# A change to a kernel

A Trainium2 kernel in raw Bass. Each change is traced through the code before it is run; then its result is given, and at the end why.

## The inputs

From the reference program:

~~~python
D_MODEL = 1024
BATCH = 1
SEQ = 1024
DEPTH = 1
CHUNK = 64
S5_WIDTH = 512
S5_GROUP = 16
S5_GROUPS = S5_WIDTH // S5_GROUP
S5_STATE = 64
CONV_WIDTH = 512
CONV_K = 3
ATTN_HEADS = 8
HEAD_DIM = 64
ATTN_WIDTH = ATTN_HEADS * HEAD_DIM
Q_BLOCK = 128
N_BRANCH = 3
MIX_WIDTH = S5_WIDTH + CONV_WIDTH + ATTN_WIDTH
D_FF = 4 * D_MODEL
IN_WIDTH = S5_WIDTH + 3 * CONV_WIDTH + 3 * ATTN_WIDTH + ATTN_HEADS + N_BRANCH * D_MODEL
EPS = 1e-6
NEG_INF = -1e30
N_HEADS = 4
MIX_W = N_HEADS * HEAD_DIM
N_BRANCH_2 = 4
ATT_LEFT_CHUNKS = 8
ATT_BAND = (ATT_LEFT_CHUNKS + 1) * CHUNK
REL_MAX = 256
REL_SIZE = REL_MAX + CHUNK
NEG_BIG = -1e30
HG_BLOCK = 16
LOG_FLOOR = 1e-30
GM_BLOCK = 128
GM_GROUPS = N_HEADS
GM_GROUP_W = MIX_W // GM_GROUPS
CONV_W = 4
LRU_C = 8.0
FFN_HIDDEN = ((8 * D_MODEL // 3 + 255) // 256) * 256
IN_SIZES = [MIX_W] * 11 + [N_BRANCH_2 * D_MODEL]
IN_COLS = sum(IN_SIZES)
_first_inputs = second_inputs
_narrow_inputs = second_inputs
def setup_inputs(seed=0):
    out = dict(first_inputs(seed))
    for name, value in second_inputs(seed + 1).items():
        if name != "x":
            out[name + "_2"] = value
    return out
def setup_inputs(seed=0):
    import zlib
    import numpy as np
    out = dict(_drawn_inputs(seed))
    spreads = {}
    factors = {'b_gate': 8.0,
     's5_a_re': 8.0,
     's5_b_re': 3.307,
     's5_b_im': 3.329,
     's5_c_re': 3.293,
     's5_c_im': 3.295}
    for name, (base, spread) in spreads.items():
        noise = np.random.default_rng([zlib.crc32(name.encode()), seed]).standard_normal(out[name].shape)
        drawn = base * np.exp(spread * noise) if base else spread * noise
        out[name] = __import__('jax').numpy.asarray(drawn.astype(out[name].dtype))
    for name, factor in factors.items():
        out[name] = (out[name] * factor).astype(out[name].dtype)
    return out
~~~

## The kernel

This version passes the check below. Parts that the changes do not touch are left out, as marked.

~~~python
import math
from contextlib import ExitStack, contextmanager
import numpy as np
import concourse.bass as bass
from concourse import mybir
from concourse.alu_op_type import AluOpType as ALU
P = 128
L = 1024
D = 1024
KT = D // P
HALF = 512
HD = 64
# ... lines 13 to 15 left out
T = 8
CH = L // T
FOX_HEADS = 8
FF1 = 4096
# ... lines 20 to 22 left out
HID2 = 2816
# ... lines 24 to 35 left out
VEC_NAMES = (("g_pre_mix", 8), ("g_post_mix", 8), ("g_pre_mlp", 8), ("g_post_mlp", 8), ("b_gate", 24),
             ("conv_w", 12), ("a_re", 16), ("a_im", 16), ("log_dt", 16),
             ("norm_mix_pre", 8), ("norm_mix_post", 8), ("norm_ffn_pre", 8), ("norm_ffn_post", 8),
# ... lines 39 to 46 left out
class Lane:
    def __init__(self, engine, sem, start):
        self.engine, self.sem = engine, sem
# ... lines 50 to 54 left out
    def after(self, *marks):
        for m in marks:
            if m is not None:
                self.engine.wait_ge(m[0], m[1])
        return self.engine
    def then(self, *marks):
        return self.after((self.sem, self.n), *marks)
    def mark(self, instruction):
        instruction.then_inc(self.sem, self.unit)
        self.n = self.n + self.unit
        self.here += self.unit
        return (self.sem, self.n)
    def last(self):
        return (self.sem, self.n)
    def turn_ago(self, mark):
        return (self.sem, mark[1] - self.per)
class Count(Lane):
    def __init__(self, sem, unit=16):
        self.sem, self.unit = sem, unit
        COUNTERS.append(self)
        self.n = self.here = self.per = 0
@contextmanager
def loop(nc, turns, per):
    start = {c: c.n for c in per}
    fixed = {c: c.n for c in COUNTERS if c not in per}
    with nc.Fori(0, turns) as i:
# ... lines 81 to 84 left out
        assert all(c.n is fixed[c] for c in fixed), [c.sem.name for c in fixed if c.n is not fixed[c]]
# ... lines 86 to 91 left out
def _build(nc, ctx, t, out):
# ... lines 93 to 101 left out
    def sem(name):
        return ctx.enter_context(nc.semaphore(name))
    def scratch(name, shape):
        return nc.dram_tensor(name, shape, F32, kind="Internal").ap()
    proj1, proj2 = scratch("proj1", (N1, P, L)), scratch("proj2", (N2, P, L))
    mixed1 = scratch("mixed1", (12, P, L))
# ... lines 108 to 113 stand in the diff
    s5_u = scratch("s5_u", (4 * P, T, CH))
    V = Lane(nc.vector, sem("vector"), 1024)
    A = Lane(nc.scalar, sem("scalar"), 1024)
    G = Lane(nc.gpsimd, sem("gpsimd"), 1024)
    PE = Lane(nc.tensor, sem("tensor"), 1024)
    load = Count(sem("load"))
    store = Count(sem("store"))
    loads = [Count(sem(f"load{n}")) for n in range(2)]
    stores = [Count(sem(f"store{n}")) for n in range(2)]
    outs = [Count(sem(f"out{n}")) for n in range(2)]
    x_in_sem = [Count(sem(f"x_in{n}")) for n in range(KT)]
    u_in = [Count(sem(f"u_in{n}")) for n in range(4)]
    s5_in = Count(sem("s5_in"))
    dl_in = Count(sem("dl_in"))
    lru_in = Count(sem("lru_in"))
    hg_in = [Count(sem(f"hg_in{n}")) for n in range(2)]
    glu_in = [Count(sem(f"glu_in{n}")) for n in range(2)]
    qk_in = Count(sem("qk_in"))
    v_in = Count(sem("v_in"))
# ... lines 133 to 139 stand in the diff
    class Woven:
        def __init__(self, tiles, n_tiles, points):
            self.tiles, self.n_tiles, self.points = tiles, n_tiles, points
# ... lines 143 to 189 left out
    bank = [ctx.enter_context(nc.psum_tensor(f"bank{i}", [P, HALF], F32)) for i in (6, 7)]
    act_hi = sb(ctx, "act_hi", [P, KT, L], F32R)
    act_lo = sb(ctx, "act_lo", [P, KT, L], F32R)
# ... lines 193 to 198 left out
    G.mark(G.then().affine_select(out=ident[:], in_=ident[:], compare_op=ALU.not_equal, fill=1.0, base=0,
                                  pattern=[[-1, P]], channel_multiplier=1))
    G.mark(G.then().memset(causal[:], 0.0))
    G.mark(G.then().affine_select(out=causal[:], in_=causal[:], compare_op=ALU.is_ge, fill=-1e30, base=0,
                                  pattern=[[-1, P]], channel_multiplier=1))
# ... lines 204 to 211 left out
    def split_unit(b, slot, fills, pieces=1):
        nc.scalar.wait_ge(s_raw[slot], 16 * fills)
        nc.scalar.wait_ge(s_mm, b + 1)
        nc.scalar.copy(whi[:, slot, :], raw[:, slot, :]).then_inc(s_whi, 1)
# ... lines 216 to 230 left out
    def products(i, base, per_turn, n_out, tiles, rhs, evict, ahead=False, own=None):
        packed = n_out * tiles == 8 * per_turn
        for o in range(n_out):
            at = (used["blocks"] + o) % 2
            reads, out_pair = pair_read[at], pair[at]
            for k in range(tiles):
# ... lines 237 to 239 left out
                if w == 0:
                    if not ahead and (own is None or n // 8 + 1 < own):
                        split_unit(b + 1, 1 - slot, i * (per_turn // 2) + ((base + n // 8 + 1) // 2 + 1))
                    if own is None or n // 8 + 1 < own:
# ... lines 244 to 249 left out
                for n_pass, (wt, a) in enumerate(((w_hi, hi), (w_hi, lo), (w_lo, hi))):
                    for h in range(2):
                        last = nc.tensor.matmul(out_pair[:, h * HALF:(h + 1) * HALF], wt, a[:, h * HALF:(h + 1) * HALF],
# ... lines 253 to 280 left out
    pair_read = [Count(sem(f"pair_read{n}"), 1) for n in range(2)]
# ... lines 282 to 301 left out
    def spread_inv_sqrt(rstd, scale, mark, g=1, rows=False, between=None):
        t_ = tok[:, 0:L // P * g]
        if rows:
# ... lines 305 to 307 left out
            V.mark(V.then().reduce_sum(t_, r3, AX.X))
            V.mark(V.then().tensor_scalar(t_, t_, scale, EPS, ALU.mult, ALU.add))
        else:
            V.mark(V.after(mark).tensor_scalar(t_, wide[:, 0:L // P * g], scale, EPS, ALU.mult, ALU.add))
        a = A.mark(A.after(V.last()).activation(t_, t_, ACT.Sqrt))
        v = V.mark(V.after(a).reciprocal(t_, t_))
        if between:
            between()
        for h in range(2):
# ... lines 317 to 322 left out
            spread = A.mark(A.after(PE.mark(last)).copy(rstd[:, h * HALF:(h + 1) * HALF],
                                                        wide[:, h * HALF:(h + 1) * HALF]))
        return spread
    class TwoBlocks:
# ... lines 327 to 332 left out
        def tile(self, o, h, k):
            b = self.base + o
            slot, half = b % 2, slice(h * HALF, (h + 1) * HALF)
# ... lines 336 to 365 left out
        def evicted(self, o, h, evict):
            at = self.pairs[o]
            evict(o, slice(h * HALF, (h + 1) * HALF), pair[at][:, h * HALF:(h + 1) * HALF], self.ready[o, h],
# ... lines 369 to 375 left out
    def half_root(n, ps, scale, mark, rows=None):
        tk = tok[:, 4 * n:4 * n + 4]
        if rows is not None:
# ... lines 379 to 393 left out
    def bridge(tail, tail_evict, y, squares, x, x_ready, sq, gain, out_dram, next_gain, head=None, head_evict=None,
               last_square=None):
        halves = [slice(h * HALF, (h + 1) * HALF) for h in range(2)]
# ... lines 397 to 413 left out
        added, split, done = {}, {}, {0: [], 1: []}
        lag = (2, KT)
        def add(h, k):
            yk, half = y[:, k, halves[h]], halves[h]
# ... lines 418 to 424 stand in the diff
                SP.wait_ge(*added[h, k])
                stores[k % 2].mark(SP.dma_start(out_dram[k][:, half], yk))
                return
            V.mark(V.after(y_scale[h]).tensor_tensor(yk, yk, bank[h][:], ALU.mult))
            added[h, k] = V.mark(V.then(x_ready[k]).scalar_tensor_tensor(yk, yk, col(gain, k), x(k)[:, half],
                                                                        ALU.mult, ALU.add))
            if h:
                SP.wait_ge(*added[1, k])
                stores[k % 2].mark(SP.dma_start(out_dram[k], y[:, k, :]))
        def step(h, k):
# ... lines 435 to 437 left out
            if not next_gain:
                return
            g = col(next_gain, k)
            a = A.mark(A.after(added[h, k]).activation(act_hi[:, k, half], yk, ACT.Copy, scale=g))
            split[h, k] = V.mark(V.after(a).scalar_tensor_tensor(act_lo[:, k, half], yk, g,
                                                                 act_hi[:, k, half].bitcast(F32),
# ... lines 444 to 453 left out
        for k in range(KT):
            step(0, k)
            if k == (1 if next_gain else 0):
                if next_gain:
# ... lines 458 to 460 left out
            if k == 2:
                half_sums(bank[1][:], squares[:, halves[1]], True, False, summed)
                sums = half_sums(bank[1][:], last_square[0], False, True, last_square[1])
            if k == 3:
                root = half_root(1, bank[1][:], 1.0 / D, sums)
            if k == 5:
                y_scale[1] = half_spread(1, bank[1][:], root)
        if next_gain:
# ... lines 469 to 471 left out
        for k in range(KT):
            step(1, k)
            if next_gain and k == 0:
                root = half_root(2, sides[0], 1.0 / D, done[0][-1], rs[:, halves[0]])
            if next_gain and k == 2:
                spread = half_spread(2, sides[0], root)
            if next_gain and k == 3:
                rs_ready = A.mark(A.after(spread).copy(rs[:, halves[0]], sides[0]))
        if next_gain:
            V.after(rs_ready)
            head.evicted(0, 0, head_evict)
# ... lines 483 to 489 left out
            V.after(A.mark(A.after(spread).copy(rs[:, halves[1]], sides[1])))
            for o, h in ((0, 1), (1, 0), (1, 1)):
                head.evicted(o, h, head_evict)
# ... lines 493 to 516 left out
    def transposes(dst, src, n, width, src_mark, rows=P, free=None, between=None, after=None):
        done = free
        for j0 in range(0, n, 4):
# ... lines 520 to 523 left out
            for j in range(m):
                dst_j = bank[0][:, j * width:(j + 1) * width]
                if rows == P:
                    last = nc.tensor.transpose(dst_j, src(j0 + j), ident[:])
                else:
                    last = nc.tensor.matmul(dst_j, src(j0 + j), ident[0:rows, 0:rows], start=True, stop=True)
            ready = PE.mark(last)
            done = A.mark(A.after(ready).copy(dst[:, j0:j0 + m, :], bank[0][:, 0:m * width]
# ... lines 532 to 570 left out
    def attention(heads, tiles, src, rows, stored, mixed, row0, head_bias, add_bias, name, beside, first_queue=nc.sync):
# ... lines 572 to 728 left out
        loaded, diagonal, read, parts = {}, {}, {}, []
# ... lines 730 to 764 left out
    def s5(first_two, first_evicts, w, stored):
        RE, IM = 0, 1
        with ExitStack() as keep:
# ... lines 768 to 856 left out
            early = small()
            got = None
            with ExitStack() as at:
# ... lines 860 to 873 left out
                for k in range(KT):
# ... lines 875 to 884 left out
                    if k == KT - 1:
                        sums = [half_sums(bank[h][:], squares[:, halves[h]], True, True, added[k]) for h in range(2)]
# ... lines 887 to 1109 left out
            gated = {}
# ... lines 1111 to 1193 left out
    def hgrn(constants, stored):
# ... lines 1195 to 1197 left out
        with ExitStack() as at:
# ... lines 1199 to 1370 left out
            sigmoids, gated = silus(0)
            logs_done = decays(0, logs(0, sigmoids, gated))
            point(8)
            for i in range(2):
# ... lines 1375 to 1380 left out
                if i == 0:
                    sigmoids, gated = silus(1)
# ... lines 1383 to 1401 left out
    def gmlp(at, ops, x):
# ... lines 1403 to 1423 left out
        for k in range(2):
            a = A.mark(A.then().activation(sq[:, k, :], v[:, k, :], ACT.Square))
            sums = row_sums(sq[:, k, :], k, 2, a)
# ... lines 1427 to 1459 left out
        for mark in freed:
# ... lines 1461 to 1472 left out
        convolved, read = [], None
# ... lines 1474 to 1517 left out
    class Operands:
        def __init__(self, at, n_in, name):
            self.hi, self.lo = (sb(at, name + n, [P, n_in, L], F32R) for n in "hl")
# ... lines 1521 to 1526 left out
        def split_turned(self, n, at):
            src = self.hi[:, at, :].bitcast(F32).rearrange("p (j m) -> p m j", j=T)
# ... lines 1529 to 1531 left out
        def split(self, first, end):
            for n in range(first, end):
                hi, lo = self.hi[:, n, :], self.lo[:, n, :]
                a = A.mark(A.after(self.arrived[n]).copy(hi, lo.bitcast(F32)))
                self.ready[n] = V.mark(V.after(a).tensor_tensor(lo, lo.bitcast(F32), hi.bitcast(F32), ALU.subtract))
        def split_of(self, n, src, mark):
            a = A.mark(A.after(mark).copy(self.hi[:, n, :], src))
            self.ready[n] = V.mark(V.after(a).tensor_tensor(self.lo[:, n, :], src, self.hi[:, n, :].bitcast(F32),
                                                            ALU.subtract))
    def merge(ops, proj, gate_row, branches, gate_bias, gates, sums, parts, stored, rows_stored, late_splits):
        tiles = 12 // branches if branches == 3 else 2
        n_out = KT * branches
        fetched, opened, high = {}, {}, {}
# ... lines 1545 to 1549 left out
        def open_gate(o):
            g, br = gates[o % branches], o % branches
            bias = col(gate_bias, 8 * br + o // branches) if gate_bias else 0.0
            opened[o] = A.mark(A.after(fetched[o]).activation(g, g, ACT.Sigmoid, bias=bias))
# ... lines 1554 to 1558 left out
        def evict(i, o, psum, ready, read):
            block, br = o // branches, o % branches
            part, g, m = parts[br % 2], gates[br], sums[block % len(sums)]
            if o == (2 if branches == 4 else 0):
                V.after(*rows_stored())
            if br == 0:
                done = read(V.then(ready, opened[o]).tensor_tensor(m, g, psum[:], ALU.mult))
            else:
                free = (G.sem, G.n - (branches == 4 and br > 1))
                done = read(V.then(ready, opened[o], free).tensor_tensor(part, g, psum[:], ALU.mult))
# ... lines 1569 to 1576 left out
            if br == branches - 1:
                high[block] = A.mark(A.after(V.last()).copy(act_hi[:, block, :], m))
            later = len(sums) > 1
            if br == (0 if later else branches - 1) and block >= later or o == n_out - 1 and later:
                b = block - (later and br == 0)
                V.mark(V.after(high[b]).tensor_tensor(act_lo[:, b, :], sums[b % len(sums)], act_hi[:, b, :].bitcast(F32),
# ... lines 1583 to 1592 left out
    mixed_in = [Count(sem(f"mixed_in{n}")) for n in range(12)]
    gate_in = [Count(sem(f"gate_in{n}")) for n in range(4)]
    class Late:
        def __init__(self, at, name):
            self.sq, self.sq_r = twins(at, name + "q", [P, L])
            self.squares, self.squares_r = twins(at, name + "ss", [P, L])
            self.hh, self.hl = sb(at, name + "hh", [P, 8, L], F32R), sb(at, name + "hl", [P, 8, L], F32R)
            self.x, self.x_r = twins(at, name + "v", [P, 2, L])
            self.y, self.y_r = twins(at, name + "y", [P, KT, L])
        def square_row(self, h, n):
            return (self.x[:, 0, 0:HALF], self.x[:, 0, HALF:L], self.sq[:, 0:HALF])[h + n]
    def mix_out(late, x_dram, gain, out_dram, next_gain, head_evict):
        y, sq, squares = late.y, late.sq, late.squares
# ... lines 1606 to 1608 left out
        x_ready = [x_in_sem[k].mark(SP.dma_start(late.hl[:, k, :].bitcast(F32), x_dram[k])) for k in range(KT)]
# ... lines 1610 to 1616 left out
        def tail_evict(o, half, psum, ready, read):
            dst = y[:, 6 + o, half]
            a = read(A.after(ready).copy(dst, psum))
# ... lines 1620 to 1625 left out
        bridge(TwoBlocks(KT, act_rhs, split=True), tail_evict, y, squares, lambda k: late.hl[:, k, :].bitcast(F32), x_ready,
               late.square_row, gain, out_dram, next_gain, TwoBlocks(KT, act_rhs, called=True), head_evict, last_square)
    def hidden_out(late, hidden, o, index, mark):
        SP.wait_ge(*mark)
        return hid_out[o].mark(SP.dma_start(hidden[index], late.x[:, o, :]))
    def first_hidden(late, hidden, gated):
        x = late.x
        def relu2(o, half, psum, ready, read):
            v = read(V.after(ready).scalar_tensor_tensor(x[:, o, half], psum, 0.0, rs[:, half], ALU.max, ALU.mult))
            a = A.mark(A.after(v).activation(x[:, o, half], x[:, o, half], ACT.Square))
            if half.start:
                hidden_out(late, hidden, o, o, a)
        def swiglu(o, half, psum, ready, read):
            v = read(V.after(ready).tensor_tensor(x[:, o, half], psum, rs[:, half], ALU.mult))
            if o == 0:
                A.mark(A.after(v).activation(x[:, 0, half], x[:, 0, half], ACT.Silu))
            else:
                v = V.mark(V.after(v, A.last()).tensor_tensor(x[:, 1, half], x[:, 0, half], x[:, 1, half], ALU.mult))
# ... lines 1644 to 1650 stand in the diff
        pairs = pairs_in_all - 2
        base = used["units"]
        V.after(*(s.last() for s in stores))
        A.after(*(s.last() for s in stores))
        stored = {}
        def evict_relu2(i, o, psum, ready, read):
# ... lines 1657 to 1659 left out
            hidden_out(late, hidden, o, 2 + o, a)
        def evict_swiglu(i, o, psum, ready, read):
# ... lines 1662 to 1664 left out
            else:
                v = V.mark(V.after(v, A.last()).tensor_tensor(x[:, 1, :], x[:, 0, :], x[:, 1, :], ALU.mult))
                hidden_out(late, hidden, 1, 1, v)
        T2, T1, T4, T3 = range(4)
        roles = ((0, H0), (T3,), (T2,), (1, H0), (T1,), (T4,), (1, H1), (0, H1))
        def operand(of, r, k):
            if len(r) == 1:
                return of[:, 2 * r[0] + k // 2, k % 2 * HALF:(k % 2 + 1) * HALF]
            return of[:, 4 * r[0] + k, r[1]]
        def two_tiles(of, r, j, n):
            if len(r) == 1:
                return of[:, 2 * r[0] + j, 0:n * HALF].rearrange("p (m c) -> p m c", c=HALF)
            return of[:, 4 * r[0] + 2 * j:4 * r[0] + 2 * j + n, r[1]]
        def side(of, r):
            return (act_hi, act_lo)[of] if len(r) == 2 else (hh, hl)[of]
        t_src = {T1: lambda k: y[:, k, H1], T2: lambda k: y[:, k, H0],
                 T3: lambda k: y[:, k + 4, H1], T4: lambda k: y[:, k + 4, H0]}
        scaled_at, summed_at, b_ready = {}, {}, {}
        def scale_row(k):
            scaled_at[k] = A.mark(A.after(V.last()).activation(y[:, k, :], y[:, k, :], ACT.Copy, scale=col(act_gain, k)))
        def differences(k):
            y0, y1 = y[:, k, :], y[:, k + 4, :]
            summed_at[T3, k] = V.mark(V.after(scaled_at[k]).scalar_tensor_tensor(
                y1[:, H1], y1[:, H1], col(act_gain, k + 4), y0[:, H1], ALU.mult, ALU.subtract))
            summed_at[T1, k] = V.mark(nc.vector.tensor_tensor(y0[:, H1], y0[:, H1], y0[:, H0], ALU.subtract))
            summed_at[T2, k] = V.mark(V.then().tensor_tensor(y0[:, H0], y0[:, H0], y1[:, H1], ALU.add))
        def fourth(k):
            y0, y1 = y[:, k, :], y[:, k + 4, :]
            summed_at[T4, k] = V.mark(V.after(summed_at[T2, k]).scalar_tensor_tensor(
                y1[:, H0], y1[:, H0], col(act_gain, k + 4), y0[:, H0], ALU.mult, ALU.subtract))
        def t_high(i, k):
            return A.mark(A.after(summed_at[i, k]).copy(operand(hh, (i,), k), t_src[i](k)))
        def t_low(i, k, high):
            b_ready[i, k] = V.mark(V.after(high).tensor_tensor(operand(hl, (i,), k), t_src[i](k),
                                                               operand(hh, (i,), k).bitcast(F32), ALU.subtract))
        first = base + 2
        n_groups = len(groups)
        total = pairs + 4 * n_groups - 1
        last = total - 1
        first_m = [sum(groups[:g]) // 2 for g in range(n_groups)]
        a, b, c, d = (pair[at][:, half] for at in range(2) for half in (H0, H1))
        w_free, sums_of, high_of, weights, done = {}, {}, {}, {}, {}
        def group_of(q):
            return (q - pairs) // 4
        def tiles_of(q):
            return 4 if q < pairs else groups[group_of(q)] // 2
        def ring(q, p):
            w = tiles_of(q) * P
            if p > 2:
                slot, at = (first + (p > 4)) % 2, (p - 3) % 2 * HALF
                return whi[:, slot, at:at + w], wlo[:, slot, at:at + w]
            if q == 0 and p == 2:
                return late.y_r[:, 4, H1], late.y_r[:, 5, H1]
            if q == 0:
                row = (late.sq_r, late.squares_r)[p]
            elif q < pairs:
                row = late.y_r[:, (0, 1, 5)[p], :]
            elif p < 2:
                row = late.x_r[:, p, :]
            else:
                row = late.y_r[:, 5, :] if q == pairs else rs_r
            return row[:, 0:w], row[:, HALF:HALF + w]
        sum_at = {4: wide[:, H0], 2: wide[:, H1], 1: bank[0][:], 6: bank[1][:]}
        def place_free(q, p):
# ... lines 1729 to 1731 left out
                if p == 2:
                    return [b_ready[T3, 0], b_ready[T3, 1]]
                return [(s_mm, first + (1 if p < 5 else 2))]
# ... lines 1735 to 1741 stand in the diff
        def quarters(q):
            u, w = first + 2 * q, tiles_of(q) * P
            r0, r1 = raw[:, u % 2, :], raw[:, (u + 1) % 2, :]
# ... lines 1745 to 1749 left out
        def w_sum(q, p):
            a11, a12, a21, a22 = quarters(q)
            w = tiles_of(q) * P
            to, s1, s2 = (sum_at[n][:, 0:w] for n in (p, 4, 2))
            if p == 1:
                raw_here(nc.vector, q)
                m = V.then(*(() if q else bridge_done)).tensor_tensor(to, a11, a21, ALU.subtract)
            elif p == 4:
                m = V.then().tensor_tensor(to, a21, a22, ALU.add)
            elif p == 2:
                m = V.then().tensor_tensor(to, s1, a11, ALU.subtract)
            else:
                m = V.then(high_of[q, 2]).tensor_tensor(to, a12, s2, ALU.subtract)
            sums_of[q, p] = V.mark(m)
        def w_high(q, p):
# ... lines 1765 to 1768 left out
            src = {0: a11, 3: a12, 5: a22}[p] if p in (0, 3, 5) else sum_at[p][:, 0:tiles_of(q) * P]
            high_of[q, p] = A.mark(nc.scalar.copy(ring(q, p)[0], src))
# ... lines 1771 to 1809 left out
        second = products(0, base, 2, 2, KT, act_rhs, evict_swiglu if gated else evict_relu2, own=2)
# ... lines 1811 to 1813 left out
        high = {}
        for k in range(4):
            differences(k)
            high[T3, k] = t_high(T3, k)
        bridge_done = [PE.last(), G.last(), A.last()]
        for k in range(4):
            t_low(T3, k, high[T3, k])
# ... lines 1821 to 1828 left out
        for k in range(4):
            high[T2, k] = t_high(T2, k)
# ... lines 1831 to 1836 left out
        for k in range(4):
            high[T1, k] = t_high(T1, k)
# ... lines 1839 to 1841 left out
        for k in range(4):
            t_low(T2, k, high[T2, k])
        w_high(0, 4)
        w_low(0, 4)
        for k in range(4):
            t_low(T1, k, high[T1, k])
# ... lines 1848 to 1854 left out
        def fourth_sums():
            for k in range(4):
                fourth(k)
                high[T4, k] = t_high(T4, k)
                if k:
                    t_low(T4, k - 1, high[T4, k - 1])
                if k == 2:
                    w_high(1, 0)
                    w_low(1, 0)
            t_low(T4, 3, high[T4, 3])
            w_low(0, 6)
# ... lines 1866 to 1872 stand in the diff
            PE.after(weights[q, p])
            if p == 0:
                PE.after(a_read[q - 1] if q else entered[0])
# ... lines 1876 to 1885 left out
            r = roles[p]
            n = tiles_of(q)
            for k in range(n):
                if q == 0 and len(r) == 1:
# ... lines 1890 to 1895 stand in the diff
                    mm = nc.tensor.matmul(at, wt, act, start=k == 0 and n_pass == 0 and p < 2,
                                          stop=k == n - 1 and n_pass == 2, skip_group_check=True)
            if p in (4, 6):
# ... lines 1899 to 1902 left out
        def seeds(q, p):
            if p == 0:
                a_to_b[q] = A.mark(A.after(done[q, 0], b_read[q - 1] if q else entered[2]).copy(b, a))
            elif p == 2:
                b_to_c[q] = A.mark(A.after(done[q, 2], c_read[q - 1] if q else entered[1]).copy(c, b))
        def scaled_into(to, psum, part):
            if gated:
                return V.mark(nc.vector.tensor_tensor(to, psum, rs[:, part], ALU.mult))
            return V.mark(nc.vector.scalar_tensor_tensor(to, psum, 0.0, rs[:, part], ALU.max, ALU.mult))
        def out_row(q, o, n, row, mark):
            SP.wait_ge(*mark)
            stored[n] = row_store(q, o).mark(SP.dma_start(hidden[n], row))
        def rows_of(q):
            if gated:
                return y[:, 4, :] if q % 2 else sq[:], y[:, 2 + q % 2, :]
            return (sq[:], y[:, 4, :]) if q % 2 else (y[:, 2, :], y[:, 3, :])
        def row_store(q, o):
            return hid_out[q % 2 if gated else 2 * (q % 2) + o]
# ... lines 1921 to 1923 left out
        def inner(q, p):
            x0, x1 = rows_of(q)
            if p == 1:
                d_mid[q] = A.mark(A.after(done[q, 1], c_mid.get(q - 1), d_read.get(q - 1)).copy(t7, d))
            elif p == 2:
                b_read[q] = A.mark(nc.scalar.copy(tu, b))
            elif p == 3:
                V.after(done[q, 3], None if gated else row_store(q, 0).last())
                a_read[q] = scaled_into(x0[:, H0], a, H0)
            elif p == 4:
                V.after(done[q, 4], d_mid[q], row_store(q, 1).last())
                c_mid[q] = V.mark(nc.vector.tensor_tensor(x1[:, H1], t7, c, ALU.add))
            elif p == 5:
                V.after(done[q, 5], b_read[q], row_store(q, 1).last())
                d_read[q] = V.mark(nc.vector.tensor_tensor(x1[:, H0], tu, d, ALU.add))
            elif p == 6:
                V.after(done[q, 6])
                c_read[q] = scaled_into(x0[:, H1], c, H1)
                rs_read[0] = c_read[q]
                later[q, 0] = A.mark(A.after(c_read[q]).activation(x0, x0, ACT.Silu if gated else ACT.Square))
            if p == later_of_4_5(q):
                V.then()
                m = scaled_into(x1, x1, slice(0, L))
                if not gated:
                    later[q, 1] = A.mark(A.after(m).activation(x1, x1, ACT.Square))
# ... lines 1949 to 1951 left out
        def finish(q):
            x0, x1 = rows_of(q)
            if not gated:
                V.after(later[q, 0])
                half_sums_of(q + 2, x0, x1)
                return
            m = V.mark(V.after(later[q, 0]).tensor_tensor(x1, x0, x1, ALU.mult))
            out_row(q, 1, q + 2, x1, m)
            if q % 2:
# ... lines 1961 to 1989 stand in the diff
            def into(dst, psum, n, fresh):
                V.after(done[q, n])
                if fresh and g == 0:
                    return V.mark(nc.vector.tensor_copy(dst, psum))
                return V.mark(V.then().tensor_tensor(dst, dst, psum, ALU.add))
            if p == 1:
                if g == 0 and i == 1:
                    V.after(*(s.last() for s in hid_out))
                if g == 0 and i == 3:
                    V.after(hid_sum.last())
                d_mid[q] = into(r1[:, H1], d, 1, True)
            elif p == 2:
                V.after(b_to_c[q])
                b_read[q] = into(r1[:, H0], b, 2, True)
            elif p == 3:
                a_read[q] = into(r0[:, H0], a, 3, True)
            elif p == 4:
                c_mid[q] = into(r1[:, H1], c, 4, False)
            elif p == 5:
                d_read[q] = into(r1[:, H0], d, 5, False)
            elif p == 6:
                c_read[q] = into(r0[:, H1], c, 6, True)
                if g == n_groups - 1:
                    squared(r0, c_read[q])
            if p == later_of_4_5(q) and g == n_groups - 1:
                squared(r1, V.last())
        squared_at = []
        def squared(row, mark):
# ... lines 2018 to 2024 stand in the diff
            if len(r) == 1:
                SP.wait_ge(*sum_stored[m + count - 1])
                src = sums[m:m + count, :, r[0] // 2, r[0] % 2 * HALF:(r[0] % 2 + 1) * HALF]
            else:
                for t_ in range(2 * m + r[0], 2 * (m + count) + r[0], 2):
                    SP.wait_ge(*(stored[t_] if t_ in stored else first_stored[1 if gated else t_ % 2]))
                src = hidden.rearrange("(m s) p l -> m s p l", s=2)[m:m + count, r[0], :, r[1]]
            return src.rearrange("m p c -> p m c")
# ... lines 2033 to 2038 stand in the diff
                here[g, n, j] = hid_in[j][n].mark(SP.dma_start(to, src))
        def load_early(g, n):
            for j in range(2):
                SP.wait_ge(*(role_ready[g - 1, n, j] if g else done[0, 0]))
                to = two_tiles(waiting[n], roles[7], j, min(2, groups[g] // 2 - 2 * j)).bitcast(F32)
                src = role_source(g, n, j)
                here[g, n, j] = hid_in[j][n].mark(SP.dma_start(to, src))
        def split_role(g, n, mark=None):
            r, kt = roles[n], groups[g] // 2
            for j in range(2):
                count = min(2, kt - 2 * j)
                hi, lo = (two_tiles(side(of, r), r, j, count) for of in range(2))
                src = (two_tiles(waiting[n], roles[7], j, count) if n in waiting else lo).bitcast(F32)
                m = A.mark(A.after(here[g, n, j], mark).copy(hi, src))
                role_ready[g, n, j] = V.mark(V.after(m).tensor_tensor(lo, src, hi.bitcast(F32), ALU.subtract))
        x_ready = {}
        after = used["units"] + 2 * total
        next_group = {pairs - 1 + 4 * g: g for g in range(n_groups)}
        def period(q):
            first_two, third = [(q, 0), (q, 1)], [(q - 1, 6)] if q else []
# ... lines 2059 to 2065 stand in the diff
                product(n, p)
                seeds(n, p)
                if n in next_group and p not in waiting:
                    load_role(next_group[n], p, done[n, p])
                if (n, p) == (last, 6):
                    split_unit(after + 1, 1 - after % 2, (after + 1) // 2 + 1)
                (inner if n < pairs else outer)(n, p)
                if q == 0 and p == 2:
# ... lines 2074 to 2097 stand in the diff
                    else:
                        split_role(opened_last, 7)
                if q == pairs and p == 2:
# ... lines 2101 to 2106 left out
                elif n == last:
                    if len(roles[p]) == 1:
                        SP.wait_ge(*done[last, p])
                        for k in (2 * roles[p][0], 2 * roles[p][0] + 1):
                            x_ready[k] = x_in_sem[k].mark(SP.dma_start(hl[:, k, :].bitcast(F32), x_dram[k]))
                    if p == 4:
                        split_unit(after, after % 2, after // 2 + 1)
# ... lines 2114 to 2121 stand in the diff
        V.after(done[last, 6])
        kt = groups[-1] // 2
        def tail_rhs(o, k):
            row = k if k < kt else 4 + k - kt
            if o == 0:
                for n in ((0, 7) if k < kt else (3, 6)):
                    PE.after(role_ready[n_groups - 1, n, (row % 4) // 2])
            return act_hi[:, row, :], act_lo[:, row, :]
# ... lines 2130 to 2137 left out
        tail = TwoBlocks(2 * kt, tail_rhs, split=True, final=not next_gain)
        bridge(tail, tail_evict, y, squares, lambda k: hl[:, k, :].bitcast(F32), x_ready,
               late.square_row, gain, out_dram, next_gain,
               TwoBlocks(KT, act_rhs, called=True) if next_gain else None, head_evict, last_square)
# ... lines 2142 to 2211 left out
        advance(n, n)
        next(merging)
    with ExitStack() as at:
# ... lines 2215 to 2221 stand in the diff
        buf = sb(at, "p2", [P, 2, L])
        stored = {row: outs[row - AQ].last() for row in (AQ, AQ + 1)}
        rows = [AK, AV, AK + 1, AV + 1, *range(BQ, N2)]
# ... lines 2225 to 2227 left out
        with Woven(products(0, used["units"], 52, 52, KT, act_rhs, evict), 52 * KT, 1) as w:
            with ExitStack() as early:
                hgrn_const, constants_beside = hgrn_constants(early)
# ... lines 2231 to 2241 left out
            next(merging)
        advance(52, 52)
        next(merging)
# ... lines 2245 to 2251 stand in the diff
def _tiles(w):
    k, n = w.shape
    return w.reshape(k // P, P, n // P, P).transpose(2, 0, 1, 3)
# ... lines 2255 to 2259 left out
def _stream(x):
# ... lines 2261 to 2275 left out
    n = HID2 // P
# ... lines 2277 to 2283 left out
def _lay_out(x):
# ... lines 2285 to 2287 left out
    v = {
        "g_pre_mix": cols(x["g_pre_mix"]), "g_post_mix": cols(x["g_post_mix"]), "g_pre_mlp": cols(x["g_pre_mlp"]),
        "g_post_mlp": cols(x["g_post_mlp"]), "b_gate": cols(x["b_gate"]), "conv_w": cols(x["conv_w"]),
        "a_re": pairs(x["s5_a_re"]), "a_im": pairs(x["s5_a_im"]),
        "log_dt": np.repeat(x["s5_log_dt"].reshape(PAIRS, 2).T, S5_P, axis=0),
        "norm_mix_pre": cols(x["norm_mix_pre_2"]), "norm_mix_post": cols(x["norm_mix_post_2"]),
        "norm_ffn_pre": cols(x["norm_ffn_pre_2"]), "norm_ffn_post": cols(x["norm_ffn_post_2"]),
# ... lines 2295 to 2336 left out
~~~

## The check

Each version is built for the chip and then run in the instruction-level simulator with its race detector on. The run must end, and the outputs must be finite and agree with the reference within bounds. A version can fail by a data race, a semaphore race, a deadlock, NaN or inf, wrong values, a read of memory that it has not written, or a refusal by the build. The simulator fills memory that was never written with NaN and refuses most reads of bytes that still belong to an earlier tile. The race detector takes semaphore waits and drains, with what follows from them, as order. Queue order serves between TensorE's matmuls and transposes, except in the row-tile case below; on another engine it does not order a compute instruction's write after an earlier compute instruction's read, whatever the distance. It also counts as data races, when nothing orders them, two engines on one PSUM bank and 32-partition quadrant, reads included; two matmuls from different row tiles of one tiling mode into one bank and quadrant; and two Pool instructions in which different Q7 cores both read or both write the same 16 partitions, the cores being counted from each operand's start partition. A wait on an engine's compute instruction covers its earlier compute instructions. Most reads of SBUF or PSUM bytes last written under another tensor's name are refused, padding included.

## Change 1, to the kernel above

~~~diff
--- before.py
+++ after.py
@@ -108,6 +108,7 @@
     mixed2 = scratch("mixed2", (8, P, L))
     x0, x1, x2, x3 = (scratch(n, (KT, P, L)) for n in ("x0", "x1", "x2", "x3"))
     hidden1, hidden2 = scratch("hidden1", (FF1 // P, P, L)), scratch("hidden2", (HID2 // P, P, L))
+    splits1, splits2 = scratch("splits1", (FF1 // P // 2, P, 2, L)), scratch("splits2", (HID2 // P // 2, P, 2, L))
     sums1, sums2 = scratch("sums1", (FF1 // P // 2, P, 2, L)), scratch("sums2", (HID2 // P // 2, P, 2, L))
     fox_cum = scratch("fox_cum", (FOX_HEADS, L))
     fox_log = scratch("fox_log", (P, L * FOX_HEADS // P))
@@ -133,7 +134,7 @@
     x0_out = Count(sem("x0_out"))
     bias_load = [Count(sem(f"bias{n}")) for n in range(2)]
     hid_out = [Count(sem(f"hid_out{n}")) for n in range(4)]
-    hid_sum = Count(sem("hid_sum"))
+    hid_sum, hid_split = Count(sem("hid_sum")), Count(sem("hid_split"))
     hid_in = [[Count(sem(f"hid_in{m}{n}")) for n in range(KT)] for m in range(2)]
     SP = nc.sync
     background = []
@@ -418,7 +419,7 @@
             if not next_gain:
                 scaled = V.mark(V.after(y_scale[h], x_ready[k]).scalar_tensor_tensor(yk, yk, col(gain, k), bank[h][:],
                                                                                      ALU.mult, ALU.mult))
-                if k in (0, 2, 4, 6):
+                if k % 4 < 3:
                     added[h, k] = G.mark(G.after(scaled, x_ready[k]).tensor_tensor(yk, yk, x(k)[:, half], ALU.add))
                 else:
                     added[h, k] = V.mark(V.then().tensor_tensor(yk, yk, x(k)[:, half], ALU.add))
@@ -1644,7 +1645,7 @@
                 if half.start:
                     hidden_out(late, hidden, 1, 0, v)
         return swiglu if gated else relu2
-    def mlp(late, x_dram, gain, out_dram, next_gain, act_gain, hidden, sums, groups, gated, head_evict=None):
+    def mlp(late, x_dram, gain, out_dram, next_gain, act_gain, hidden, sums, splits, groups, gated, head_evict=None):
         sq, squares, hh, hl, x, y = late.sq, late.squares, late.hh, late.hl, late.x, late.y
         H0, H1 = slice(0, HALF), slice(HALF, L)
         pairs_in_all = sum(groups) if gated else sum(groups) // 2
@@ -1735,7 +1736,7 @@
             if q == 1 and p < 3:
                 return [b_ready[T2, 1], b_ready[T1, 1], b_ready[T4, 1], done[0, 2] if p == 2 else None]
             if q == pairs and p < 2:
-                return [x_read[0], done[q - 1, p]]
+                return [hid_split.last(), done[q - 1, p]]
             if q == pairs + 1 and p == 2:
                 return [rs_read[0], done[q - 1, 2]]
             return [done[q - 1, p]]
@@ -1866,7 +1867,7 @@
         entered = {0: pair_read[0].last(), 1: pair_read[1].last(), 2: pair_read[0].last()}
         a_to_b, b_to_c, a_read, c_mid, c_read, d_mid, d_read, b_read = ({} for _ in range(8))
         t7, tu = squares[:, H0], squares[:, H1]
-        x_read, rs_read = [None], [None]
+        sum_split, rs_read, x_r = [None], [None], late.x_r
         def product(q, p):
             at = (a, d, b, a, c, d, c)[p]
             hi, lo = ring(q, p)
@@ -1890,6 +1891,8 @@
                     PE.after(b_ready[r[0], k])
                 if q >= pairs and (q - pairs) % 4 == 0 and k % 2 == 0:
                     PE.after(role_ready[group_of(q), p, k // 2])
+                    if p in (4, 5) and split_ahead(group_of(q)):
+                        PE.after(role_ready[group_of(q), p, 1])
                 w_hi, w_lo = (w[:, k * P:(k + 1) * P] for w in (hi, lo))
                 b_hi, b_lo = operand(side(0, r), r, k), operand(side(1, r), r, k)
                 for n_pass, (wt, act) in enumerate(((w_hi, b_hi), (w_hi, b_lo), (w_lo, b_hi))):
@@ -1961,29 +1964,38 @@
                 V.then()
                 half_sums_of((q + 2) // 2, y[:, 2, :], x1)
         sum_stored = {}
+        split_stored = {}
+        def split_ahead(g):
+            return g < n_groups - 1
         def half_sums_of(m, even, odd):
             def to(i):
                 return y[:, 6 + i // 2, i % 2 * HALF:(i % 2 + 1) * HALF]
-            V.after(hid_sum.last())
+            V.after(hid_sum.last(), sum_split[0])
             V.mark(nc.vector.tensor_tensor(to(T3), odd[:, H1], even[:, H1], ALU.subtract))
             V.mark(nc.vector.tensor_tensor(to(T1), even[:, H1], even[:, H0], ALU.subtract))
             V.mark(V.then().tensor_tensor(to(T2), even[:, H0], to(T3), ALU.add))
             v = V.mark(V.then().tensor_tensor(to(T4), odd[:, H0], to(T2), ALU.subtract))
             SP.wait_ge(*v)
             sum_stored[m] = hid_sum.mark(SP.dma_start(sums[m], y[:, 6:8, :]))
-            return v
+            if m >= first_m[-1]:
+                return
+            src = y[:, 6:8, :].rearrange("p s c -> p (s c)")[:, HALF:3 * HALF]
+            high = A.mark(A.after(hid_split.last(), v, *first_stored).copy(x_r[:, 0, :], src))
+            low = V.mark(V.after(high).tensor_tensor(x_r[:, 1, :], src, x_r[:, 0, :].bitcast(F32), ALU.subtract))
+            sum_split[0] = low
+            SP.wait_ge(*low)
+            split_stored[m] = hid_split.mark(SP.dma_start(splits[m], x[:]))
         early = [0] if gated else [0, 1]
         first_stored = [s.last() for s in hid_out]
         early_in = {}
         def early_load(m):
             for s in first_stored:
                 SP.wait_ge(*s)
-            if x_read[0]:
-                SP.wait_ge(*x_read[0])
+            SP.wait_ge(*hid_split.last())
             early_in[m] = [hid_in[n][0].mark(SP.dma_start(x[:, n, :], hidden[2 * m + n])) for n in range(2)]
         def early_sums(m):
             V.after(*early_in[m])
-            x_read[0] = half_sums_of(m, x[:, 0, :], x[:, 1, :])
+            half_sums_of(m, x[:, 0, :], x[:, 1, :])
         def outer(q, p):
             g, i = group_of(q), (q - pairs) % 4
             r0, r1 = y[:, 2 * i, :], y[:, 2 * i + 1, :]
@@ -2018,7 +2030,7 @@
             m = A.mark(A.after(mark, *squared_at[-1:]).activation(sq[:], row, ACT.Square))
             squared_at.append(G.mark(G.after(m).tensor_tensor(squares[:], squares[:], sq[:], ALU.add)))
         here, role_ready = {}, {}
-        waiting = {4: act_hi, 5: act_lo}
+        waiting = {0: act_hi, 1: act_lo}
         def role_source(g, n, j):
             r, kt = roles[n], groups[g] // 2
             m, count = first_m[g] + 2 * j, min(2, kt - 2 * j)
@@ -2033,6 +2045,14 @@
         def load_role(g, n, *marks):
             for m in marks:
                 SP.wait_ge(*m)
+            if n in (4, 5) and split_ahead(g):
+                m, t_ = first_m[g], roles[n][0]
+                SP.wait_ge(*split_stored[m + 3])
+                for j, half in ((0, hh), (1, hl)):
+                    to = half[:, 2 * t_:2 * t_ + 2, :].rearrange("p s (m c) -> p (s m) c", c=HALF).bitcast(F32)
+                    src = splits[m:m + 4, :, j, (H0, H1)[n - 4]].rearrange("m p c -> p m c")
+                    role_ready[g, n, j] = hid_in[j][n].mark(SP.dma_start(to, src))
+                return
             for j in range(2):
                 to = two_tiles(side(1, roles[n]), roles[n], j, min(2, groups[g] // 2 - 2 * j)).bitcast(F32)
                 src = role_source(g, n, j)
@@ -2059,7 +2079,7 @@
             if q == last:
                 return [*first_two, *third, (q, 2), (q, 3), (q, 4), (q, 5), (q, 6)]
             return [*first_two, *third, (q, 2), (q, 3), *((q, p) for p in ((5, 4) if q else (4, 5)))]
-        split_late = {(0, 0): 2, (0, 1): 3, (-1, 6): 5, (0, 2): 4, (0, 5): 6}
+        split_late = {0: 2, 1: 3, 6: 5, 2: 4, 5: 6}
         for q in range(total):
             changing, opened, opened_last = (next_group.get(n) for n in (q, q - 1, q - 2))
             for n, p in period(q):
@@ -2074,24 +2094,24 @@
                     fourth_sums()
                 if q and p == 0:
                     w_low(q, 4)
-                    if q % 2 == 0 and q // 2 <= len(early):
-                        early_sums(early[q // 2 - 1])
                 if q and p == 6 and n < last:
                     w_high(q, 6)
                 if q and p == 2:
                     w_low(q, 6)
+                    if 2 <= q < 2 + len(early):
+                        early_sums(early[q - 2])
                     if q <= pairs and not gated:
                         rows_out(q - 1)
-                if changing is not None and p in (3, 5):
-                    split_role(changing, 0 if p == 3 else 1)
-                if opened is not None and (n - q, p) in split_late:
-                    split_role(opened, split_late[n - q, p], done[q - 1, 5])
+                if changing is not None and p in (1, 2):
+                    split_role(changing, p - 1, done[q, p - 1])
+                if opened is not None and p in split_late and not (p in (6, 2) and split_ahead(opened)):
+                    split_role(opened, split_late[p])
                 if 0 < q < pairs - 1 and p == 3:
                     finish(q - 1)
                 if p == 4 and 0 <= q - (pairs - (1 if gated else 0)) < 2:
                     finish(q - (1 if gated else 2))
                 if q + 2 in next_group and p in (0, 1):
-                    load_early(next_group[q + 2], 4 + p)
+                    load_early(next_group[q + 2], p)
                 if opened_last == n_groups - 1 and p in (0, 5):
                     if p == 0:
                         load_role(opened_last, 7, *(role_ready[opened_last, r, j] for r in waiting for j in range(2)))
@@ -2114,8 +2134,8 @@
                         fetch_unit(after + 2, after % 2)
             if q < last:
                 w_fetch(q + 1)
-            if q % 2 == 0 and q // 2 < len(early):
-                early_load(early[q // 2])
+            if 1 <= q < 1 + len(early):
+                early_load(early[q - 1])
         advance(2 * total, 2 * total)
         PE.after(a_read[last], b_read[last], c_read[last], d_read[last])
         A.after(done[last, 6])
@@ -2215,7 +2235,7 @@
         late = Late(at, "f1")
         SP.wait_ge(*x0_out.last())
         mix_out(late, x0, "g_post_mix", x1, "g_pre_mlp", first_hidden(late, hidden1, False))
-        mlp(late, x1, "g_post_mlp", x2, "norm_mix_pre", "g_pre_mlp", hidden1, sums1, (8, 8, 8, 8), False,
+        mlp(late, x1, "g_post_mlp", x2, "norm_mix_pre", "g_pre_mlp", hidden1, sums1, splits1, (8, 8, 8, 8), False,
             first_rows(proj2, AQ, late.x))
         barrier()
     with ExitStack() as at:
@@ -2245,7 +2265,7 @@
     with ExitStack() as at:
         late = Late(at, "f2")
         mix_out(late, x2, "norm_mix_post", x3, "norm_ffn_pre", first_hidden(late, hidden2, True))
-        mlp(late, x3, "norm_ffn_post", out, None, "norm_ffn_pre", hidden2, sums2, (8, 8, 6), True)
+        mlp(late, x3, "norm_ffn_post", out, None, "norm_ffn_pre", hidden2, sums2, splits2, (8, 8, 6), True)
     for s, n in ((0, (used["units"] + 2) // 2), (1, (used["units"] + 1) // 2)):
         SP.wait_ge(s_raw[s], 16 * n)
     barrier()
~~~

### Trace

1. The diff, hunk by hunk.
- New DRAM scratch `splits1` (16, P, 2, L) and `splits2` (11, P, 2, L).
- New DMA counter `hid_split`.
- `bridge.add`, final branch: GpSimd adds for `k % 4 < 3`.
- `mlp` gains the argument `splits`.
- `place_free`, `q == pairs and p < 2`: `hid_split.last()` replaces `x_read[0]`.
- `x_read` is removed; `sum_split` and `x_r = late.x_r` are added.
- `product`: an extra PE wait on `role_ready[g, p, 1]` for p in (4, 5).
- `half_sums_of`: ScalarE writes `x_r[:, 0, :]`, VectorE writes `x_r[:, 1, :]`, and `x[:]` is stored to `splits[m]`. `early_load` waits on `hid_split.last()`.
- `waiting` becomes roles 0 and 1.
- `load_role` for roles 4 and 5 loads `hh` and `hl` from `splits`.
- `split_late` is keyed by p. `early_sums`, `early_load` and `split_role` move, and `load_early` takes `p` instead of `4 + p`.
- The two callers pass `splits1` and `splits2`.

2. Counts. First MLP: groups (8,8,8,8), `pairs` = 16 − 2 = 14, `first_m` = [0,4,8,12], `next_group` = {13,17,21,25}, `early` = [0,1]. Second MLP: (8,8,6), `pairs` = 20, `first_m` = [0,4,8], `early` = [0]. Splits exist for m < 12 and m < 8, inside both shapes. `split_ahead` groups have kt = 4, which matches `splits[m:m + 4]`.

3. Columns. `to(i)` places T2, T1, T4, T3 at flattened columns 0, 512, 1024, 1536. `HALF:3 * HALF` is therefore T1 then T4. Role 4 is T1 and reads H0; role 5 is T4 and reads H1. The destination `half[:, 2 * t_:2 * t_ + 2, :]` viewed as four 512-wide tiles matches `operand`: row `2 * r[0] + k // 2`, half `k % 2`. j = 0 holds hi and goes to `hh`; j = 1 holds lo and goes to `hl`. The mapping is right.

4. Are PE's operands ordered? At k = 0 PE waits on `role_ready[g, p, 0]` and, by the new line, on `role_ready[g, p, 1]`. Both DMAs have then landed. The overwrite of `hh`/`hl` follows `done[n, p]` in `load_role`. For group 0, n = 13, p = 4 comes last in the period, after product (13, 4). Closed by that mark.

5. Are the keys of `split_stored` present? First MLP, group 0 needs key 3. `finish(q - 1)` at p == 3 gives m = q + 1, so m = 3 is traced at q = 2. Group 2 needs key 11, traced at q = 10. Second MLP: `half_sums_of((q + 2) // 2, ...)` for odd q, so m = 3 comes from `finish(5)` and m = 7 from `finish(13)`; both precede q = 19 and q = 23. Waiting on key m + 3 covers m..m+2 only if those stores come earlier on `hid_split`. Each store follows a ScalarE copy that waited on the previous `hid_split.last()`, so the stores are serial. Trace order in the first MLP is 0, 2, 3, 1, 4: `finish(0)` at (q=1, p=3) gives m = 2, before `early_sums(0)` at (2, 2). The order is thus 2, 0, 3, 1. Key 3 precedes the store of m = 1.

6. Follow that inversion. `load_role(0, 4)` waits on `split_stored[3]` and reads `splits[0:4]`, which includes m = 1, stored at q = 3. Is it ordered otherwise? SP has already passed `SP.wait_ge(*low)` for later m, up to q = 12. Each such `low` follows a `high` that waited on `hid_split.last()`, a value at or beyond the store of m = 1. The SP wait precedes the load on the same sequencer. The chain of waits closes it.

7. The sharing of `x` between early loads and splits, first MLP. Trace order:
- q = 1, p = 3: `finish(0)` splits m = 2 into `x_r` and stores it; `hid_split` target 16.
- End of q = 1: `early_load(0)` waits on `first_stored` and on `hid_split` ≥ 16, then loads `x[:, 0]` and `x[:, 1]`.
- q = 2, period order (2,0), (2,1), (1,6), (2,2), (2,3). At (2,2) `early_sums(0)` reads x on VectorE. `high` waits on `v`, which covers those reads. Store target 32.
- q = 2, p = 3: `finish(1)`, m = 3, `high` waits on 32; target 48.
- End of q = 2: `early_load(1)` waits on 48. At (3,2) `early_sums(1)` runs before `finish(2)` at (3,3).
No split falls between a load and its sums. In the second MLP, `early_load(0)` is at the end of q = 1, `early_sums(0)` at (2,2), and the first split from `finish(1)` at (2,3). The same order holds.

8. `y[:, 6:8, :]` reuse. The next sums wait on `hid_sum.last()` and on `sum_split[0]`, the `low` that followed ScalarE's read. For m ≥ `first_m[-1]` the older `low` remains and still covers the last split. `low` reads sums that VectorE wrote, through `high`, which waited on `v`. `first_stored` is assigned before any call.

9. Names. `x_r` and `x` are twins; the definition of `twins` is left out. The store reads `x[:]` after writes through `x_r`, and `low` reads `x_r`. The printed lines do not show whether these are one tensor name. The DMAs are F32 to F32, so no cast is asked of SP.

10. `place_free` at q = pairs. The ring writes `x_r[:, p, :]` after `hid_split.last()`. Late finishes give m = 14, 15 (first MLP) and m = 10 (second), which return before splitting. The last store covers all earlier readers of x, since it follows `v` and `low`. The counter is nonzero by then.

11. Staging area for `waiting`: `roles[7]` = (0, H1), rows 0..3, in `act_hi` for role 0 and `act_lo` for role 1. Role 7 is absent from the products p = 0..6. `load_early(g, p)` runs at q = 11, 15, 19, 23. It waits on `role_ready[g - 1, n, j]`, the VectorE read of the staging from `split_role` at q = 13 for g = 1; the key exists. For g = 0 it needs `stored` rows 0..7, long since traced. For g = 3 at q = 23 all rows are stored.

12. `split_role(changing, p - 1, done[q, p - 1])`. At q = 13, p = 1 splits role 0 after `done[13, 0]`, and p = 2 splits role 1 after `done[13, 1]`. Role 0 writes `act` rows 0..3 H0 and role 3 reads rows 4..7 H0, so they are disjoint. Role 1 writes `hh`/`hl` rows 6, 7, read only by p = 1. The p = 6 trip in that period matches neither value.

13. `split_late` without its mark. At q = 14: p0 splits role 2, p1 role 3, p5 role 6; (13,6) and p2 are the places of roles 5 and 4. Each `here` comes from `load_role`, which waited on `done[13, p]`. Role 6 is loaded at (13,6), before p5. Roles 5 and 4 are skipped when split ahead. In the last group they take the ordinary load and split; with kt = 3 the count for j = 1 is 1. Period q holds only one p = 6, so the new keys are unambiguous.

14. Role 7 of the last group: `load_role(..., 7, role_ready[g, r, j] for r in waiting)` writes the `act_lo` staging after role 1's split read it. `split_role(7)` writes the `act_hi` staging on ScalarE after `here`, which followed role 0's reads.

15. `hid_in[j][n]`: every increment is waited on, by ScalarE or PE, before the next DMA on that counter. `hid_in[n][0]` serves `early_load` at q = 1, 2 and `load_early` at q = 11; SP's waits on later VectorE marks lie between.

16. GpSimd adds in `bridge`. Consecutive Pool instructions on 128 partitions from partition 0 keep each core on its own 16 partitions. Operands are SBUF, and the store waits on `added[h, k]`.

17. Deadlock. New waits all name marks traced earlier, so no cycle forms in trace order.

18. Weighing. No fault follows from the printed lines. The riskiest new access is the load of `splits[0:4]` waiting only on `split_stored[3]`. It is closed by `SP.wait_ge(*low)` together with `A.after(hid_split.last(), v, ...)`. The twin naming and several left-out lines remain unseen. The forecast is a pass.

Verdict before the run: it passes the check (chance of passing: 77 in 100).

### Result

The version read memory that it had not written, or went out of bounds.

~~~text
RuntimeError: Attempt to read data for sbuf tensor f1v (id: 67) accessed memory that's potentially conflicting with
  - f1v_r (line 97, 
~~~

## Trying a fix

The message refuses a read of tensor f1v (id 67), named with f1v_r; line 97 belongs to f1v_r and its text is cut. `Late` makes both by `twins(at, name + "v", [P, 2, L])`: `late.x` is likely f1v and `late.x_r` f1v_r over the same bytes. In `half_sums_of`, `high` writes `x_r[:, 0, :]` and `low` writes `x_r[:, 1, :]`, 2 x 1024 columns; the added store then reads both rows as `x[:]`. The waits order the bytes, but their last writer has the other name. Step 9 left this open. The store has to read under the writer's name. `x_r[:].bitcast(F32)` keeps the rounded F32R writes that `high` and `low` need, and the same line serves the second MLP. `early_sums` reads `x` after a load written as `x`, so it needs no change.

~~~diff
--- before.py
+++ after.py
@@ -1985,5 +1985,5 @@
             sum_split[0] = low
             SP.wait_ge(*low)
-            split_stored[m] = hid_split.mark(SP.dma_start(splits[m], x[:]))
+            split_stored[m] = hid_split.mark(SP.dma_start(splits[m], x_r[:].bitcast(F32)))
         early = [0] if gated else [0, 1]
         first_stored = [s.last() for s in hid_out]
~~~

The store now reads the name that both writers used, with the same shape, bytes and count of 16, so no wait moves. The bitcast keeps source and destination F32, as the loads into `hl` do. The run stopped at likely the first such store, so the loads of `splits`, the moved role splits and the values are untested. The traced waits cover them; the left-out lines are the remaining risk. Chance of passing: 84 in 100.

The patched version passed the check.

The run confirms that reading under the writers' name satisfies the check, and that both MLPs then end with right values; the patched version was not run on a chip. If the two handles cover the same bytes, which is a guess at `twins`, left out, the patch only quiets the check: the store moves the same bytes under the same waits. It gives up no overlap and no part of the change. No other printed place needs mending.

## Why change 1 failed

The rule comes from the check's description: most reads of SBUF or PSUM bytes last written under another tensor's name are refused, whatever waits order them.

In the passing kernel the printed reads of `x`, such as those in `hidden_out` and `early_sums`, follow writes through `x`, and the rows that `ring` takes from `x_r` are read through `x_r`.

If the twins cover the same bytes, only the checker objects. This is not run on a chip.

The trace in hindsight. Step 9 reached the place: "The store reads `x[:]` after writes through `x_r`". It stopped at "The printed lines do not show whether these are one tensor name". Step 18 then said "No fault follows from the printed lines" and ranked another access as riskiest. It listed the twin naming among what remained unseen, yet it forecast a pass.

`twins` is left out, but the printed code pointed to two names. `Late` keeps two handles each for `sq`, `squares`, `x` and `y`, whereas a second dtype of one tensor, such as `hl`, is taken with `.bitcast`. The line that makes `low` reads `x_r[:, 0, :].bitcast(F32)`, so the store was the one new read that crossed handles.

Some counts were off. Step 6's "up to q = 12" should be q = 10, because splits end at m = 11. Step 5's first order "0, 2, 3, 1, 4" was wrong, and its later "2, 0, 3, 1" is right; that inversion also stands in the patched version. In step 7 the first split of the second MLP is that of m = 0, inside `early_sums(0)`, not that of `finish(1)`; it follows the reads of `x`, so the order still holds. Step 13's "Period q holds only one p = 6" is false for q == `last`, whose period holds two; `opened` is None there, so the keys still do not clash. Step 11's "`stored` rows 0..7" is loose: by `role_source`, role 0 waits only for even rows, and role 1 waits for the sums through `sum_stored`. Step 15's "by ScalarE or PE" leaves out VectorE, which waits in `early_sums` for the loads of `early_load`; the order holds in both steps.

To carry over. When a change adds a read of a buffer that has two handles, such as `x` and `x_r`, check that it uses the handle of the last writer, bitcast where the dtype differs. A read that crosses handles is the leading risk unless the code shows them to be one tensor.
